# A change to a kernel

A Trainium2 kernel in Tile. Each change is traced through the code before it is run; then its result is given, and at the end why.

## The inputs

From the reference program:

~~~python
D_MODEL = 1024
BATCH = 1
SEQ = 512
DEPTH = 2
N_MIXERS = 2
S5_GROUP = 16
S5_GROUPS = D_MODEL // S5_GROUP
S5_STATE = 64
N_HEADS = 16
HEAD_DIM = D_MODEL // N_HEADS
IDX_HEADS = 8
IDX_DIM = 64
TOPK_MAX = 256
Q_BLOCK = 128
ROPE_THETA = 10000.0
D_FF = ((8 * D_MODEL // 3 + 255) // 256) * 256
N_S5 = (DEPTH + 1) // 2
N_DSA = DEPTH // 2
DSA_PROJ = 3 * D_MODEL + IDX_HEADS * IDX_DIM + IDX_DIM + IDX_HEADS
EPS = 1e-6
kernel_name = 'hybrid_s5_dsa_swiglu_trunk'
_drawn_inputs = setup_inputs
def setup_inputs(seed: int = 0) -> dict:
    key = jax.random.key(seed)
    ks = jax.random.split(key, 20)
    f32 = jnp.float32
    nrm = lambda k, shape, s: jax.random.normal(k, shape, f32) * s
    x = jax.random.normal(ks[0], (BATCH, SEQ, D_MODEL), f32)
    n_idx = jnp.arange(S5_STATE, dtype=f32)
    s5_lambda_re = -0.5 + nrm(ks[1], (N_S5, S5_GROUPS, S5_STATE), 0.01)
    s5_lambda_im = math.pi * n_idx[None, None, :] + nrm(ks[2], (N_S5, S5_GROUPS, S5_STATE), 0.01)
    s5_log_dt = jax.random.uniform(ks[3], (N_S5, S5_GROUPS), f32, math.log(1e-3), math.log(1e-1))
    s5_b_re = nrm(ks[4], (N_S5, S5_GROUPS, S5_STATE, S5_GROUP), (2 * S5_GROUP) ** -0.5)
    s5_b_im = nrm(ks[5], (N_S5, S5_GROUPS, S5_STATE, S5_GROUP), (2 * S5_GROUP) ** -0.5)
    s5_c_re = nrm(ks[6], (N_S5, S5_GROUPS, S5_GROUP, S5_STATE), (2 * S5_STATE) ** -0.5)
    s5_c_im = nrm(ks[7], (N_S5, S5_GROUPS, S5_GROUP, S5_STATE), (2 * S5_STATE) ** -0.5)
    s5_d = nrm(ks[8], (N_S5, D_MODEL), 1.0)
    s5_w_glu = nrm(ks[9], (N_S5, D_MODEL, 2 * D_MODEL), D_MODEL ** -0.5)
    dsa_w_in = nrm(ks[10], (N_DSA, D_MODEL, DSA_PROJ), D_MODEL ** -0.5)
    dsa_q_norm = 1.0 + nrm(ks[11], (N_DSA, HEAD_DIM), 0.02)
    dsa_k_norm = 1.0 + nrm(ks[12], (N_DSA, HEAD_DIM), 0.02)
    dsa_w_o = nrm(ks[13], (N_DSA, D_MODEL, D_MODEL), D_MODEL ** -0.5)
    ffn_w_gate_up = nrm(ks[14], (DEPTH, D_MODEL, 2 * D_FF), D_MODEL ** -0.5)
    ffn_w_down = nrm(ks[15], (DEPTH, D_FF, D_MODEL), D_FF ** -0.5)
    norm_mix = 1.0 + nrm(ks[16], (DEPTH, D_MODEL), 0.02)
    norm_ffn = 1.0 + nrm(ks[17], (DEPTH, D_MODEL), 0.02)
    return {'x': x, 's5_lambda_re': s5_lambda_re, 's5_lambda_im': s5_lambda_im, 's5_log_dt': s5_log_dt,
            's5_b_re': s5_b_re, 's5_b_im': s5_b_im, 's5_c_re': s5_c_re, 's5_c_im': s5_c_im,
            's5_d': s5_d, 's5_w_glu': s5_w_glu, 'dsa_w_in': dsa_w_in, 'dsa_q_norm': dsa_q_norm,
            'dsa_k_norm': dsa_k_norm, 'dsa_w_o': dsa_w_o, 'ffn_w_gate_up': ffn_w_gate_up,
            'ffn_w_down': ffn_w_down, 'norm_mix': norm_mix, 'norm_ffn': norm_ffn}
def setup_inputs(seed=0):
    import zlib
    import numpy as np
    out = dict(_drawn_inputs(seed))
    spreads = {}
    factors = {'s5_lambda_re': 8.0, 'dsa_q_norm': 8.0, 'dsa_k_norm': 8.0, 'norm_mix': 2.902}
    for name, (base, spread) in spreads.items():
        noise = np.random.default_rng([zlib.crc32(name.encode()), seed]).standard_normal(out[name].shape)
        drawn = base * np.exp(spread * noise) if base else spread * noise
        out[name] = jnp.asarray(drawn.astype(out[name].dtype))
    for name, factor in factors.items():
        out[name] = (out[name] * factor).astype(out[name].dtype)
    return out
~~~

## The kernel

This version passes the check below. Parts that the changes do not touch are left out, as marked.

~~~python
from contextlib import ExitStack
import numpy as np
import concourse.bass as bass
import concourse.tile as tile
from concourse import mybir
from concourse.masks import make_identity
from concourse._compat import with_exitstack
F32 = mybir.dt.float32
F32R = mybir.dt.float32r
BF16 = mybir.dt.bfloat16
I32 = mybir.dt.int32
AF = mybir.ActivationFunctionType
# ... lines 13 to 15 left out
P = 128
D = 1024
S = 512
KT = D // P
# ... lines 20 to 23 left out
G = 64
H16 = 16
SP = 64
GP = G // 2
T8 = 8
NCH = S // T8
UN = 8
UGP = GP // UN
# ... lines 32 to 41 left out
NH = 16
HD = 64
IH = 8
TOPK = 128
FILL = -1.0e30
GONE = -3.0e38
NEG = 2.0**100
NA = 15
NB = 4
def rope_consts():
    inv = (10000.0 ** (-np.arange(0, HD, 2) / HD)).astype(np.float32)
    ang = np.arange(S, dtype=np.float32)[:, None] * inv[None, :]
    cos = np.cos(ang).astype(np.float32)
# ... lines 55 to 68 stand in the diff
    def add(self, a, b, out=None):
        return self.tt(a, b, ALU.add, out)
    def sub(self, a, b, out=None):
        return self.tt(a, b, ALU.subtract, out)
# ... lines 73 to 85 stand in the diff
        n = self.ts(x, LOG2E, ROUND, ALU.mult, ALU.add)
        self.ts(n, -ROUND, None, ALU.add, out=n)
# ... lines 88 to 94 stand in the diff
        return self.stt(q, 1.0, ni.bitcast(F32), ALU.add, ALU.mult, out)
    def cos_sin(self, th):
        n = self.ts(th, TWO_PI, ROUND, ALU.mult, ALU.add)
        self.ts(n, -ROUND, None, ALU.add, out=n)
        r = self.stt(n, -PIO2[0], th, ALU.mult, ALU.add)
        self.stt(n, -PIO2[1], r, ALU.mult, ALU.add, r)
        self.stt(n, -PIO2[2], r, ALU.mult, ALU.add, r)
        r2 = self.mul(r, r)
        s = self.ts(r2, SINC[0], SINC[1], ALU.mult, ALU.add)
        k = self.ts(r2, COSC[0], COSC[1], ALU.mult, ALU.add)
        m = self.ts(n, 0.25, ROUND, ALU.mult, ALU.add)
        self.mul(s, r2, s)
        self.mul(k, r2, k)
# ... lines 108 to 114 left out
        self.ts(k, 1.0, None, ALU.add, out=k)
# ... lines 116 to 118 left out
        self.mul(sq, q, sq)
        c = self.mul(k, cq)
        t = self.mul(s, sq)
        s2 = self.mul(s, cq)
        t2 = self.mul(k, sq)
        return self.sub(c, t, c), self.add(s2, t2, s2)
    def cmul(self, ar, ai, br, bi, outr, outi, tmp):
        t1, t2, t3, t4 = tmp
        self.mul(ar, br, t1)
        self.mul(ai, bi, t2)
        self.mul(ar, bi, t3)
        self.mul(ai, br, t4)
        return self.sub(t1, t2, outr), self.add(t3, t4, outi)
class Trunk:
    def __init__(self, tc, ctx):
        self.tc, self.nc = tc, tc.nc
        nc = tc.nc
        self.cp = ctx.enter_context(tc.tile_pool(name="const", bufs=1))
        self.xp = ctx.enter_context(tc.tile_pool(name="xp", bufs=1))
        self.hp = ctx.enter_context(tc.tile_pool(name="hp", bufs=1))
        self.wp = ctx.enter_context(tc.tile_pool(name="wp", bufs=3))
        self.ap = ctx.enter_context(tc.tile_pool(name="ap", bufs=1))
        self.tp = ctx.enter_context(tc.tile_pool(name="tp", bufs=2))
        self.pp = ctx.enter_context(tc.tile_pool(name="pp", bufs=4, space=PSUM))
        self.ident = self.cp.tile([P, P], F32, name="ident")
        make_identity(nc, self.ident)
        self.ones = self.cp.tile([P, P], F32, name="ones")
        nc.vector.memset(self.ones, 1.0)
        self.mean = self.cp.tile([P, 1], F32, name="mean")
        nc.vector.memset(self.mean, 1.0 / D)
        self.mhalf = self.cp.tile([P, 8], F32, name="mhalf")
        nc.vector.memset(self.mhalf, -0.5)
        self.x = None
    def slot(self, tag, shape, name, dt=F32):
        return self.ap.tile(shape, dt, name=name, tag=tag)
    def scratch(self, k, shape, name, dt=F32):
        return self.xp.tile(shape, dt, name=name, tag=f"x{k}")
    def hslot(self, k, shape, name, dt=F32):
        return self.hp.tile(shape, dt, name=name, tag=f"h{k}")
    def tmp(self, tag, name=None):
        bufs = dict(A=2, B=2, ssq=1)[tag]
        return self.tp.tile([P, S], F32, name=name or tag, tag=tag, bufs=bufs)
    def acc(self):
        return self.pp.tile([P, S], F32, name="acc", bufs=4)
    def tr(self):
        return self.pp.tile([P, S], F32, name="tr", bufs=2)
    def lg(self):
        return self.pp.tile([P, S], F32, name="lg", bufs=2)
    def wblock(self, src, nk, cols, lo_engine=None):
        nc = self.nc
        raw_t = self.wp.tile([P, KT * P], F32, name="w_raw", bufs=2)
        hi_t = self.wp.tile([P, KT * P], F32R, name="w_hi", bufs=3)
        lo_t = self.wp.tile([P, KT * P], F32R, name="w_lo", bufs=3)
        raw, hi, lo = (t[:, : nk * cols] for t in (raw_t, hi_t, lo_t))
        v = "p (k c) -> p k c"
        nc.sync.dma_start(out=raw.rearrange(v, k=nk), in_=src)
        nc.scalar.activation(hi, raw, AF.Copy)
        if lo_engine is None:
            nc.vector.tensor_tensor(lo, raw, hi, op=ALU.subtract)
        else:
            lo_engine.tensor_tensor(lo, raw, hi, op=ALU.subtract)
        return hi.rearrange(v, k=nk), lo.rearrange(v, k=nk)
# ... lines 181 to 185 left out
    def norm_split(self, gain):
        nc = self.nc
        h = []
        ssq = self.tmp("ssq")
        for k in range(KT):
            hk = self.hslot(k, [P, 2, S], f"h{k}", F32R)
            nc.scalar.activation(hk[:, 0], self.x[k], AF.Copy, scale=gain[:, k : k + 1])
            nc.vector.scalar_tensor_tensor(
                hk[:, 1], self.x[k], gain[:, k : k + 1], hk[:, 0], op0=ALU.mult, op1=ALU.subtract)
            if k == 0:
                nc.scalar.activation(ssq, self.x[k], AF.Square)
            else:
                sq = self.tmp("A", "sq")
                nc.scalar.activation(sq, self.x[k], AF.Square)
                nc.vector.tensor_tensor(ssq, ssq, sq, op=ALU.add)
            h.append(hk)
        pr = self.tr()
        for t in range(TB):
            nc.tensor.matmul(pr[:, t : t + 1], lhsT=ssq[:, t * P : (t + 1) * P], rhs=self.mean, start=True, stop=True)
# ... lines 205 to 209 left out
    def rinv_bcast(self, rt):
        nc = self.nc
        diag = self.tmp("A", "diag")
        for t in range(TB):
            nc.vector.tensor_scalar(diag[:, t * P : (t + 1) * P], self.ident, rt[:, t : t + 1], None, op0=ALU.mult)
        pb = self.tr()
        nc.tensor.matmul(pb, lhsT=self.ones, rhs=diag, start=True, stop=True)
        rinv = self.tmp("ssq", "rinv")
        nc.vector.tensor_copy(rinv, pb)
        return rinv
    def ffn(self, gain, w_gu, w_dn):
# ... lines 221 to 226 left out
        for f in range(NA):
            a.append(("a", f))
        for f in range(NA, FT):
            a.append(("b", (f - NA) // 2, (f - NA) % 2))
        at, big = [], {}
        for f in range(FT):
            ps = []
            for off in (0, FF):
                whi, wlo = self.wblock(gu[:, :, off + f * P : off + (f + 1) * P], KT, P)
                pt = self.acc()
                for k in range(KT):
                    self.mm3(pt, whi[:, k], wlo[:, k], h[k], k == 0, k == KT - 1)
                ps.append(pt)
            g = self.tmp("A", "g")
            nc.vector.tensor_tensor(g, ps[0], rinv, op=ALU.mult)
            nc.scalar.activation(g, g, AF.Silu)
            u = self.tmp("B", "u")
            nc.vector.tensor_tensor(u, ps[1], rinv, op=ALU.mult)
            nc.vector.tensor_tensor(u, u, g, op=ALU.mult)
            if a[f][0] == "a":
                t = self.slot(f"a{f}", [P, 2, S], f"f{f}", F32R)
            else:
                _, i, j = a[f]
                if i not in big:
                    big[i] = self.slot(f"b{i}", [P, 2, 2, S], f"fb{i}", F32R)
                t = big[i][:, j]
            nc.scalar.activation(t[:, 0], u, AF.Copy)
            nc.vector.tensor_tensor(t[:, 1], u, t[:, 0], op=ALU.subtract)
            at.append(t)
        for d in range(KT):
            pt = self.acc()
# ... lines 258 to 262 left out
                    self.mm3(pt, whi[:, j], wlo[:, j], at[f], f == 0, f == FT - 1)
                f0 += n
            nc.vector.tensor_tensor(self.x[d], pt, self.x[d], op=ALU.add)
    def s5(self, gain_row, x_ap, lre, lim, ldt, b_re, b_im, c_re, c_im, d_ap, w_glu):
        nc = self.nc
        V, PL, AC, PE = nc.vector, nc.gpsimd, nc.scalar, nc.tensor
        ident = self.ident
        tc = self.tc
        wg = w_glu.rearrange("(k p) f -> p k f", p=P)
        st = ExitStack()
        sp = st.enter_context(tc.tile_pool(name="s5s", bufs=1, side="right"))
        U = [self.hslot(i, [P, 16, NCH], f"U{i}") for i in range(4)]
        def Ug(g):
# ... lines 276 to 290 stand in the diff
        lam = sp.tile([GP, 2, P], F32, name="lam")
        nc.sync.dma_start(out=lam[:, 0], in_=lre.rearrange("(gp g2) p -> gp (g2 p)", g2=2))
        nc.sync.dma_start(out=lam[:, 1], in_=lim.rearrange("(gp g2) p -> gp (g2 p)", g2=2))
        ldt2 = sp.tile([GP, 2], F32, name="ldt2")
        nc.sync.dma_start(out=ldt2, in_=ldt.rearrange("(gp g2) -> gp g2", g2=2))
# ... lines 296 to 302 stand in the diff
        for j in range(T8):
            t = self.slot(f"a{j}", [NCH, D], f"xc{j}")
# ... lines 305 to 321 stand in the diff
        PE.transpose(pp[:, 0:GP], lam[:, 0], ident[:GP, :GP])
        PE.transpose(pp[:, GP : 2 * GP], lam[:, 1], ident[:GP, :GP])
# ... lines 324 to 330 stand in the diff
        er = sm.exp(sm.mul(lr, dt))
        co, si = sm.cos_sin(sm.mul(li, dt))
        V.memset(pwr[:, 0], 1.0)
        V.memset(pwi[:, 0], 0.0)
        ar = sm.mul(er, co, pwr[:, 1])
        ai = sm.mul(er, si, pwi[:, 1])
        den = sm.mul(lr, lr, cm[0])
        d2 = sm.mul(li, li, cm[1])
        a1 = sm.ts(ar, -1.0, None, ALU.add)
        rd = sm.add(den, d2, cm[2])
        V.reciprocal(rd, rd)
        fr = sm.mul(a1, lr)
        t1 = sm.mul(ai, li, cm[0])
        fi = sm.mul(ai, lr)
        t2 = sm.mul(a1, li, cm[1])
        sm.add(fr, t1, fr)
# ... lines 347 to 401 stand in the diff
            AC.activation(junk, xc[j], AF.Square, accum_out=ss[:, j : j + 1])
# ... lines 403 to 410 stand in the diff
                    AC.activation(xn[:, :, j], i_, AF.Copy, scale=rj[:, j : j + 1])
                else:
                    V.tensor_scalar(xn[:, :, j], i_, rj[:, j : j + 1], None, op0=ALU.mult)
            pu = self.tr()
            for g in range(8):
                PE.transpose(pu[:, g * NCH : (g + 1) * NCH], xn[:, g].rearrange("p j h -> p (j h)"), ident[:NCH, :NCH])
            AC.activation(U[q // 2][:, (q % 2) * 8 : (q % 2 + 1) * 8].rearrange("p g c -> p (g c)"), pu, AF.Copy)
        NG = UGP * 2 * H16
        MM = []
        CZ = []
        for i in range(2):
            m = self.slot(f"a{10 + i}", [P, T8, NG], f"M{i}")
            PL.memset(m, 0.0)
            MM.append(m)
            cz = sp.tile([P, 2, UGP, 2, H16], F32, name=f"Cz{i}")
            PL.memset(cz, 0.0)
            CZ.append(cz)
        RT = self.scratch(7, [P, 2, UGP, NCH], "RT")
        PL.memset(RT, 0.0)
        y = []
# ... lines 431 to 450 stand in the diff
                pt = self.tr()
                for j in range(UGP):
# ... lines 453 to 462 stand in the diff
                for i in range(2):
                    PE.matmul(o, lhsT=W[:, i, j].rearrange("p s h -> p (s h)"),
                              rhs=cz[:, i, j].rearrange("p a b -> p (a b)"), start=i == 0, stop=i == 1)
            Kd = sp.tile([P, NG], F32, name="Kd", bufs=2)
            V.tensor_tensor(Kd, pk[:, :NG], Dd[:, u * NG : (u + 1) * NG], op=ALU.add)
            M = MM[u % 2]
            for i in range(T8):
                nc.sync.dma_start(out=M[0 : (i + 1) * H16, i], in_=Kd[(T8 - 1 - i) * H16 : P])
            E = self.tp.tile([P, 2, UGP, NCH], F32, name="E", tag="A")
            ES = self.tp.tile([P, 2, UGP, NCH], F32, name="ES", tag="B")
            PL.memset(E[:, 0, :, 0:1], 1.0)
            PL.memset(E[:, 1, :, 0:1], 0.0)
            for i in range(6):
                n = 1 << i
                sh = [P, 2, UGP, n]
                e1t = sp.tile([P, 2, UGP, NCH // 2], F32, name="e1")
                e2t = sp.tile([P, 2, UGP, NCH // 2], F32, name="e2")
                e1, e2 = e1t[:, :, :, :n], e2t[:, :, :, :n]
                mr = ephr[:, i, gs].unsqueeze(1).unsqueeze(3).to_broadcast(sh)
                mi = ephi[:, i, :, gs].unsqueeze(3).to_broadcast(sh)
                PL.tensor_tensor(e1, E[:, :, :, :n], mr, op=ALU.mult)
                PL.tensor_tensor(e2, E[:, ::-1, :, :n], mi, op=ALU.mult)
                PL.tensor_tensor(E[:, :, :, n : 2 * n], e1, e2, op=ALU.add)
            AC.activation(ES[:, 0], E[:, 1], AF.Copy)
            AC.activation(ES[:, 1], E[:, 1], AF.Copy, scale=-1.0)
            AC.activation(RT[:, u % 2, :, 1:], r8[:, gs].unsqueeze(2).to_broadcast([P, UGP, NCH - 1]), AF.Copy)
            return WT, M, E, ES
        def unit_scan(u, WT, M, E, ES):
            ps = self.lg()
            S4 = ps.rearrange("p (i g c) -> p i g c", i=2, g=UGP)
            for i in range(2):
                for j in range(UGP):
                    for g2 in range(2):
                        hs = slice(g2 * SP, (g2 + 1) * SP)
                        PE.matmul(S4[hs, i, j], lhsT=WT[:, i, j, hs], rhs=Ug((u * UGP + j) * 2 + g2),
                                  start=True, stop=True)
            sh = [P, 2, UGP, NCH]
            z1 = self.scratch(2, sh, "z1")
            z2 = self.scratch(3, sh, "z2")
            z = self.scratch(4, sh, "z")
            Eb = E[:, 0:1].to_broadcast(sh)
            V.tensor_tensor(z1, S4, Eb, op=ALU.mult)
            V.tensor_tensor(z2, S4[:, ::-1], ES, op=ALU.mult)
            V.tensor_tensor(z1, z1, z2, op=ALU.add)
            fl = "p i g c -> p (i g c)"
# ... lines 508 to 549 stand in the diff
            yk = self.slot(f"a{u}", [P, 2, S], f"y{u}", F32R)
            pv = pt.rearrange("p (i c) -> p i c", c=NCH)
            hi = yk[:, 0].rearrange("p (c i) -> p i c", i=T8)
            lo = yk[:, 1].rearrange("p (c i) -> p i c", i=T8)
            AC.activation(hi, pv, AF.Copy)
            V.tensor_tensor(lo, pv, hi, op=ALU.subtract)
            y.append(yk)
        part = []
        def glu_part(d):
            if d % 2 == 0:
                part.append(self.slot(f"b{d // 2}", [P, 2, 2, S], "part"))
            pd = part[d // 2][:, d % 2]
            for i, off in enumerate((0, D)):
                whi, wlo = self.wblock(wg[:, 0:KS, off + d * P : off + (d + 1) * P], KS, P)
                pt = self.acc()
                for k in range(KS):
# ... lines 566 to 573 stand in the diff
                for _ in range(-(-len(todo) // (UN - u))):
                    glu_part(todo.pop(0))
            unit_out(u, X, tab[1])
            tab = nxt
        xr = []
        xt = x_ap.rearrange("(t p) d -> p t d", p=P)
        for t in range(TB):
            r = self.slot(f"a{8 + t}", [P, D], f"xr{t}")
            nc.sync.dma_start(out=r, in_=xt[:, t])
            xr.append(r)
        self.x = []
        for k in range(KT):
            xk = self.xp.tile([P, S], F32, name=f"xk{k}", tag=f"x{k}")
            px = self.tr()
            for t in range(TB):
                PE.transpose(px[:, t * P : (t + 1) * P], xr[t][:, k * P : (k + 1) * P], ident)
            AC.activation(xk, px, AF.Copy)
            self.x.append(xk)
        for d in range(KT):
            ps = []
            for i, off in ((1, D), (0, 0)):
                whi, wlo = self.wblock(wg[:, KS:KT, off + d * P : off + (d + 1) * P], KT - KS, P)
                pt = self.acc()
                for k in range(KS, KT):
                    self.mm3(pt, whi[:, k - KS], wlo[:, k - KS], y[k], k == KS, k == KT - 1)
                ps.append(pt)
            sg = self.tmp("A", "sg")
            vl = self.tmp("B", "vl")
            V.tensor_tensor(sg, ps[0], part[d // 2][:, d % 2, 1], op=ALU.add)
            AC.activation(sg, sg, AF.Sigmoid)
            V.tensor_tensor(vl, ps[1], part[d // 2][:, d % 2, 0], op=ALU.add)
            V.tensor_tensor(vl, vl, sg, op=ALU.mult)
            V.tensor_tensor(self.x[d], self.x[d], vl, op=ALU.add)
        st.close()
    def rope(self, sp, out, src, tab, t, nh):
        nc = self.nc
        H = HD // 2
        cosb = tab[:, t, 0:HD].unsqueeze(1).to_broadcast([P, nh, HD])
        a = sp.tile([P, S], F32, name="rope_a")[:, : nh * HD].rearrange("p (h d) -> p h d", d=HD)
        b = sp.tile([P, S], F32, name="rope_b")[:, : nh * HD].rearrange("p (h d) -> p h d", d=HD)
        nc.vector.tensor_tensor(a, src, cosb, op=ALU.mult)
        for lo, hi in ((0, H), (H, 0)):
            nc.vector.tensor_tensor(
                b[:, :, lo : lo + H], src[:, :, hi : hi + H],
                tab[:, t, HD + lo : HD + lo + H].unsqueeze(1).to_broadcast([P, nh, H]), op=ALU.mult)
        nc.vector.tensor_tensor(out, a, b, op=ALU.add)
    def dsa(self, gain, w_in, qg, kg, w_o, rope_ap):
        nc, tc = self.nc, self.tc
        V, PL, AC, PE = nc.vector, nc.gpsimd, nc.scalar, nc.tensor
# ... lines 623 to 625 left out
        sp = st.enter_context(tc.tile_pool(name="dsas", bufs=1, side="right", reuse_waits="tile"))
        h, rt = self.norm_split(gain)
        rtab = self.slot("b1", [P, 3, TB, 2 * HD], "rtab")
        nc.scalar.dma_start(out=rtab[:, 0], in_=rope_ap.rearrange("(t p) c -> p t c", p=P))
        H = HD // 2
        for i, g in ((1, qg), (2, kg)):
            gbt = sp.tile([P, HD], F32, name=f"rope_g{i}")
            nc.scalar.dma_start(out=gbt, in_=g.rearrange("(o d) -> o d", o=1).to_broadcast([P, HD]))
            for dst, src in ((slice(0, HD), slice(0, HD)), (slice(HD, HD + H), slice(H, HD)),
                             (slice(HD + H, 2 * HD), slice(0, H))):
                n = dst.stop - dst.start
                V.tensor_tensor(rtab[:, i, :, dst], rtab[:, 0, :, dst],
                                gbt[:, src].unsqueeze(1).to_broadcast([P, TB, n]), op=ALU.mult)
        itab, qtab, ktab = rtab[:, 0], rtab[:, 1], rtab[:, 2]
        negi = sp.tile([P, P], BF16, name="negi")
        V.tensor_scalar(negi, self.ident, NEG, None, op0=ALU.mult)
        masks = [sp.tile([P, (b + 1) * P], BF16, name=f"mask{b}") for b in range(TB)]
        V.memset(masks[0], 0.0)
        PL.affine_select(out=masks[0], in_=masks[0], compare_op=ALU.is_ge, fill=-1.0, base=0,
                         pattern=[[-1, P]], channel_multiplier=1)
        r2 = sp.tile([P, TB], F32, name="r2")
        V.tensor_tensor(r2, rt, rt, op=ALU.mult)
# ... lines 648 to 652 left out
        qT2 = [self.slot(f"a{i}", [P, 2, S], f"qT{i}") for i in range(4)]
        kT2 = [self.slot(f"a{4 + i}", [P, 2, S], f"kT{i}") for i in range(4)]
        qT = [qT2[i // 2][:, i % 2] for i in range(8)]
        kT = [kT2[i // 2][:, i % 2] for i in range(8)]
        vv = [self.slot(f"a{8 + t}", [P, D], f"v{t}") for t in range(TB)]
        qi2 = [self.slot(f"a{12 + i}", [P, 2, S], f"qiT{i}") for i in range(2)]
        qiT = [qi2[i // 2][:, i % 2] for i in range(4)]
        kiT = self.slot("a14", [P, S], "kiT")
        sco = self.slot("b0", [P, 2048], "sco")
        def project(c0, n):
            pts = [self.acc() for _ in range(TB)]
            for k0 in range(0, KT, 2):
                whi, wlo = self.wblock(win[:, k0 : k0 + 2, c0 : c0 + n], 2, n, PL)
                for t in range(TB):
                    ts = slice(t * P, (t + 1) * P)
                    for j in range(2):
                        k = k0 + j
                        for i, (l, w) in enumerate(((0, whi), (1, whi), (0, wlo))):
                            PE.matmul(pts[t][:, :n], lhsT=h[k][:, l, ts], rhs=w[:, j],
                                      start=(k == 0 and i == 0), stop=(k == KT - 1 and i == 2))
            return pts
        def head_norm(src, nh, t, out):
            sqv = self.tmp("A", "hn_sq")[:, : nh * HD].rearrange("p (h d) -> p h d", d=HD)
            AC.activation(sqv, src, AF.Square)
            ms = sp.tile([P, 8], F32, name="hn_ms", bufs=2)
            V.reduce_sum(ms[:, :nh], sqv, axis=AX.X)
            V.tensor_scalar(ms[:, :nh], ms[:, :nh], r2[:, t : t + 1], EPS, op0=ALU.mult, op1=ALU.add)
            pw = sp.tile([P, 8], F32, name="hn_pw", bufs=2)
            PL.tensor_tensor(pw[:, :nh], ms[:, :nh], self.mhalf[:, :nh], op=ALU.pow)
            V.tensor_scalar(out, pw[:, :nh], rt[:, t : t + 1], None, op0=ALU.mult)
# ... lines 683 to 717 left out
        def score(b):
            L = (b + 1) * P
            sc = scores[b - 1]
            for i in range(IH):
                hs = slice((i % 2) * HD, (i % 2 + 1) * HD)
# ... lines 723 to 728 left out
                else:
                    V.scalar_tensor_tensor(sc, rl[:, :L], wi[:, b, i : i + 1], sc, op0=ALU.mult, op1=ALU.add)
            PL.affine_select(out=sc[:, b * P : L], in_=sc[:, b * P : L], compare_op=ALU.is_ge, fill=FILL,
                             base=0, pattern=[[-1, P]], channel_multiplier=1)
        def select(b):
            sc = scores[b - 1]
            for r in range(TOPK // 8):
                m8 = sp.tile([P, 8], F32, name="m8", bufs=4)
                V.max(m8, sc)
                V.match_replace(out=sc, in_to_replace=m8, in_values=sc, imm_value=GONE)
            V.tensor_scalar(masks[b], sc, GONE / 2, -1.0, op0=ALU.is_gt, op1=ALU.mult)
        def qkv(half):
            pk = project(D + half * 512, 512)
            for t in range(TB):
                fk = sp.tile([P, 8], F32, name="fk", bufs=2)
                head_norm(hv(pk[t], 8), 8, t, fk)
                ro = self.tmp("B", "rope_o")
                self.rope(sp, hv(ro, 8), hv(pk[t], 8), ktab, t, 8)
                V.tensor_tensor(hv(ro, 8), hv(ro, 8), fk.unsqueeze(2).to_broadcast([P, 8, HD]), op=ALU.mult)
                put_T(ro, kT[half * 4 : half * 4 + 4], t)
            pq = project(half * 512, 512)
            for t in range(TB):
# ... lines 751 to 753 left out
                ro = self.tmp("B", "rope_o")
                self.rope(sp, hv(ro, 8), hv(pq[t], 8), qtab, t, 8)
                put_T(ro, qT[half * 4 : half * 4 + 4], t)
            pv = project(2 * D + half * 512, 512)
            for t in range(TB):
                AC.activation(vv[t][:, half * 512 : (half + 1) * 512], pv[t], AF.Copy, scale=rt[:, t : t + 1])
        oo = []
        def make_o():
            big = [self.slot(t, [P, 2, 2, S], "o" + t, F32R) for t in ("b2", "b3", "b0")]
            for i in range(6):
                oo.append(big[i // 2][:, i % 2])
            for i in range(2):
                oo.append(self.slot(f"a{12 + i}", [P, 2, S], f"oa{i}", F32R))
        def attend(half, b):
            L = (b + 1) * P
            po = self.acc()
            rs = sp.tile([P, 8], F32, name="rs", bufs=2)
            for i in range(8):
                hh = half * 8 + i
                hs = slice((hh % 2) * HD, (hh % 2 + 1) * HD)
                sc = sq_[:, b, hh : hh + 1]
                pl = self.lg()
                PE.matmul(pl[:, :L], lhsT=qT[hh // 2][hs, b * P : L], rhs=kT[hh // 2][hs, :L], start=True, stop=False)
                PE.matmul(pl[:, :L], lhsT=negi, rhs=masks[b], start=False, stop=True)
                mx = sp.tile([P, 1], F32, name="mx", bufs=4)
                V.reduce_max(mx, pl[:, :L], axis=AX.X)
                nm = sp.tile([P, 1], F32, name="nm", bufs=4)
                V.tensor_scalar(nm, mx, sc, -1.0, op0=ALU.mult, op1=ALU.mult)
                pe = sp.tile([P, S], F32, name="pe", bufs=2)
                sm = sp.tile([P, 1], F32, name="sm", bufs=4)
                AC.activation(pe[:, :L], pl[:, :L], AF.Exp, bias=nm, scale=sc, accum_out=sm)
                V.reciprocal(rs[:, i : i + 1], sm)
                pt = self.tr()
                for j in range(b + 1):
                    PE.transpose(pt[:, j * P : (j + 1) * P], pe[:, j * P : (j + 1) * P], self.ident)
                pT = sp.tile([P, S], F32, name="pT", bufs=2)
                AC.activation(pT[:, :L], pt[:, :L], AF.Copy)
                for j in range(b + 1):
                    PE.matmul(po[:, i * HD : (i + 1) * HD], lhsT=pT[:, j * P : (j + 1) * P],
                              rhs=vv[j][:, hh * HD : (hh + 1) * HD], start=(j == 0), stop=(j == b))
            ot = self.tmp("A", "ot")
            V.tensor_tensor(hv(ot, 8), hv(po, 8), rs.unsqueeze(2).to_broadcast([P, 8, HD]), op=ALU.mult)
            pt = self.tr()
            for i in range(4):
                PE.transpose(pt[:, i * P : (i + 1) * P], ot[:, i * P : (i + 1) * P], self.ident)
            sl = slice(b * P, (b + 1) * P)
            for i in range(4):
                o = oo[half * 4 + i]
                AC.activation(o[:, 0, sl], pt[:, i * P : (i + 1) * P], AF.Copy)
                V.tensor_tensor(o[:, 1, sl], pt[:, i * P : (i + 1) * P], o[:, 0, sl], op=ALU.subtract)
        def out_proj(half):
            for d in range(KT):
                whi, wlo = self.wblock(wo[:, half * 4 : half * 4 + 4, d * P : (d + 1) * P], 4, P)
                pt = self.acc()
# ... lines 808 to 824 left out
    def store(self, out):
        nc = self.nc
        ov = out.rearrange("(t p) d -> p t d", p=P)
        for k in range(KT):
            pt = self.tr()
            for t in range(TB):
                nc.tensor.transpose(pt[:, t * P : (t + 1) * P], self.x[k][:, t * P : (t + 1) * P], self.ident)
            o = self.tmp("A", "o")
            nc.scalar.activation(o, pt, AF.Copy)
            nc.sync.dma_start(out=ov[:, :, k * P : (k + 1) * P], in_=o.rearrange("p (t c) -> p t c", c=P))
@with_exitstack
def kernel_body(
    ctx, tc, x, lre, lim, ldt, b_re, b_im, c_re, c_im, d_skip, w_glu, w_in, qg, kg, w_o, w_gu, w_dn,
    norm_mix, norm_ffn, rope_tab, out,
# ... lines 839 to 852 stand in the diff
    m.store(out[0])
_INS = [
    "x", "s5_lambda_re", "s5_lambda_im", "s5_log_dt", "s5_b_re", "s5_b_im", "s5_c_re", "s5_c_im", "s5_d",
    "s5_w_glu", "dsa_w_in", "dsa_q_norm", "dsa_k_norm", "dsa_w_o", "ffn_w_gate_up", "ffn_w_down", "norm_mix",
    "norm_ffn",
]
_OUTS = [((1, 512, 1024), "float32")]
def kernel(**inputs):
    import numpy as _np
    import concourse.bacc as _bacc
    import concourse.tile as _tile
    from concourse import mybir as _mybir
    from concourse.bass_utils import run_bass_kernel_spmd as _run
# ... lines 866 to 869 left out
    for name, a in named.items():
        arrays[f"in_{name}_dram"] = a
        args.append(nc.dram_tensor(f"in_{name}_dram", a.shape, _mybir.dt.from_np(a.dtype), kind="ExternalInput").ap())
    for i, (shape, dtype) in enumerate(_OUTS):
        dt = _mybir.dt.from_np(_np.dtype(dtype))
        args.append(nc.dram_tensor(f"out_{i}_dram", shape, dt, kind="ExternalOutput").ap())
# ... lines 876 to 879 left out
~~~

## The check

Each version is built for the chip and then run in the instruction-level simulator with its race detector on. The run must end, and the outputs must be finite and agree with the reference within bounds. A version can fail by a data race, a semaphore race, a deadlock, NaN or inf, wrong values, a read of memory that it has not written, or a refusal by the build. The simulator fills memory that was never written with NaN and refuses most reads of bytes that still belong to an earlier tile. Tile gives a tile its slot at its first write; tiles of one tag take their slots in the order in which the code first writes them, while other ready work may be reordered; a deadlock over slots is found when the kernel is built.

## Change 1, to the kernel above

~~~diff
--- before.py
+++ after.py
@@ -55,14 +55,14 @@
     sin = np.sin(ang).astype(np.float32)
     return np.concatenate([cos, cos, -sin, sin], axis=1)
 class Small:
-    def __init__(self, nc, pool, shape, tag):
-        self.nc, self.pool, self.shape, self.tag, self.n = nc, pool, list(shape), tag, 0
+    def __init__(self, eng, pool, shape, tag):
+        self.eng, self.pool, self.shape, self.tag, self.n = eng, pool, list(shape), tag, 0
     def new(self, dt=F32):
         self.n += 1
         return self.pool.tile(self.shape, dt, name=f"{self.tag}{self.n}")
     def tt(self, a, b, op, out=None):
         out = self.new() if out is None else out
-        self.nc.vector.tensor_tensor(out, a, b, op=op)
+        self.eng.tensor_tensor(out, a, b, op=op)
         return out
     def mul(self, a, b, out=None):
         return self.tt(a, b, ALU.mult, out)
@@ -73,13 +73,13 @@
     def ts(self, a, s1, s2, op0, op1=None, out=None):
         out = self.new() if out is None else out
         if op1 is None:
-            self.nc.vector.tensor_scalar(out, a, s1, None, op0=op0)
+            self.eng.tensor_scalar(out, a, s1, None, op0=op0)
         else:
-            self.nc.vector.tensor_scalar(out, a, s1, s2, op0=op0, op1=op1)
+            self.eng.tensor_scalar(out, a, s1, s2, op0=op0, op1=op1)
         return out
     def stt(self, a, s, b, op0, op1, out=None):
         out = self.new() if out is None else out
-        self.nc.vector.scalar_tensor_tensor(out, a, s, b, op0=op0, op1=op1)
+        self.eng.scalar_tensor_tensor(out, a, s, b, op0=op0, op1=op1)
         return out
     def exp(self, x, out=None):
         x = self.ts(x, -87.0, 88.0, ALU.max, ALU.min)
@@ -88,7 +88,7 @@
         r = self.stt(n, -LN2_HI, x, ALU.mult, ALU.add, x)
         self.stt(n, -LN2_LO, r, ALU.mult, ALU.add, r)
         ni = self.new(I32)
-        self.nc.vector.tensor_scalar(ni, n, 8388608.0, 127.0 * 8388608.0, op0=ALU.mult, op1=ALU.add)
+        self.eng.tensor_scalar(ni, n, 8388608.0, 127.0 * 8388608.0, op0=ALU.mult, op1=ALU.add)
         q = self.ts(r, EXPC[0], None, ALU.mult, out=n)
         for cf in EXPC[1:] + (1.0,):
             self.stt(q, cf, r, ALU.add, ALU.mult, q)
@@ -276,15 +276,17 @@
             return U[g // 16][:, g % 16]
         hB = self.hslot(4, [P, 2, GP, H16], "hB")
         hC = self.hslot(5, [P, 2, GP, H16], "hC")
-        hE = self.hslot(6, [P, 2, GP, H16], "hE")
-        Br, Bd = hB[:, 0], hB[:, 1]
-        Bs, Cr = hC[:, 0], hC[:, 1]
-        Cd, Cs = hE[:, 0], hE[:, 1]
+        Br, Bd, Bs = hB[:, 0], hB[:, 1], hC[:, 0]
+        pst = [hC[:, 1].rearrange("p g h -> p (g h)").rearrange("p (k g) -> p k g", k=T8),
+               self.tmp("ssq", "psti").rearrange("p (k g) -> p k g", k=T8)]
+        Cst = self.hslot(6, [P, G, H16], "Cst")
+        Csw = sp.tile([P, G, H16], F32, name="Csw")
         Dd = self.hslot(7, [P, D], "Dd")
-        nCi = sp.tile([P, GP, H16], F32, name="nCi")
         pwr = sp.tile([P, 9, GP], F32, name="pwr")
         pwi = sp.tile([P, 9, GP], F32, name="pwi")
-        pws = sp.tile([P, 9, GP], F32, name="pws")
+        qr = sp.tile([P, T8, GP], F32, name="qr")
+        qi = sp.tile([P, T8, GP], F32, name="qi")
+        qs = sp.tile([P, T8, GP], F32, name="qs")
         ephr = sp.tile([P, 6, GP], F32, name="ephr")
         ephi = sp.tile([P, 6, 2, GP], F32, name="ephi")
         r8 = sp.tile([P, GP], F32, name="r8")
@@ -296,7 +298,7 @@
         bst = []
         for i, a in enumerate((b_re, b_im)):
             t = self.slot(f"b{i}", [GP, P, H16], f"braw{i}")
-            nc.scalar.dma_start(out=t, in_=a.rearrange("(gp g2) p h -> gp (g2 p) h", g2=2))
+            nc.sync.dma_start(out=t, in_=a.rearrange("(gp g2) p h -> gp (g2 p) h", g2=2))
             bst.append(t)
         xc = []
         xv = x_ap.rearrange("(c j) d -> c j d", j=T8)
@@ -305,17 +307,15 @@
             nc.sync.dma_start(out=t, in_=xv[:, j])
             xc.append(t)
         gb = self.slot("a12", [P, GP, 2, H16], "gb")
-        nc.scalar.dma_start(out=gb.rearrange("p a b c -> p (a b c)"),
-                            in_=gain_row.rearrange("(o d) -> o d", o=1).to_broadcast([P, D]))
-        cst = []
-        for i, a in enumerate((c_re, c_im)):
-            t = self.scratch(5 + i, [P, 4, 2, SP], f"craw{i}")
-            av = a.rearrange("(gh gl g2) h p -> gh g2 gl h p", gl=8, g2=2)
-            for gh in range(4):
-                for g2 in range(2):
-                    nc.scalar.dma_start(out=t[:, gh, g2], in_=av[gh, g2])
-            cst.append(t)
-        nc.scalar.dma_start(out=Dd, in_=d_ap.rearrange("(o d) -> o d", o=1).to_broadcast([P, D]))
+        nc.sync.dma_start(out=gb.rearrange("p a b c -> p (a b c)"),
+                          in_=gain_row.rearrange("(o d) -> o d", o=1).to_broadcast([P, D]))
+        craw = self.slot("b2", [P, 8, 3, SP], "craw")
+        for i, a in ((0, c_re), (1, c_im), (2, c_re)):
+            nc.sync.dma_start(out=craw[:, :, i], in_=a.rearrange("g h p -> (g h) p").rearrange("(q r) p -> r q p", q=8))
+        nc.sync.dma_start(out=Dd, in_=d_ap.rearrange("(o d) -> o d", o=1).to_broadcast([P, D]))
+        sgn = sp.tile([P, 1], F32, name="sgn")
+        V.memset(sgn[:SP], 1.0)
+        V.memset(sgn[SP:], -1.0)
         ldb = sp.tile([GP, 2, SP], F32, name="ldb")
         V.tensor_copy(ldb, ldt2.unsqueeze(2).to_broadcast([GP, 2, SP]))
         pp = self.tr()
@@ -324,7 +324,7 @@
         PE.transpose(pp[:, 2 * GP : 3 * GP], ldb.rearrange("p a b -> p (a b)"), ident[:GP, :GP])
         prm = sp.tile([P, 3, GP], F32, name="prm")
         V.tensor_copy(prm.rearrange("p a b -> p (a b)"), pp[:, : 3 * GP])
-        sm = Small(nc, sp, [P, GP], "sm")
+        sm = Small(V, sp, [P, GP], "sm")
         cm = [sm.new() for _ in range(4)]
         lr, li = prm[:, 0], prm[:, 1]
         dt = sm.exp(prm[:, 2])
@@ -347,55 +347,56 @@
         sm.sub(fi, t2, fi)
         sm.mul(fr, rd, fr)
         sm.mul(fi, rd, fi)
+        pwt = self.scratch(3, [P, 4, 4, GP], "pwt")
         for k0, n in ((1, 1), (2, 2), (4, 4)):
-            sc = Small(nc, sp, [P, n, GP], f"pw{n}_")
-            tmp = [sc.new() for _ in range(4)]
+            sc = Small(V, sp, [P, n, GP], f"pw{n}_")
+            tmp = [pwt[:, i, :n] for i in range(4)]
             mr = pwr[:, k0].unsqueeze(1).to_broadcast([P, n, GP])
             mi = pwi[:, k0].unsqueeze(1).to_broadcast([P, n, GP])
             sc.cmul(pwr[:, 1 : 1 + n], pwi[:, 1 : 1 + n], mr, mi,
                     pwr[:, k0 + 1 : k0 + 1 + n], pwi[:, k0 + 1 : k0 + 1 + n], tmp)
-        V.tensor_tensor(pws, pwr, pwi, op=ALU.add)
-        bg = []
-        for i in range(2):
+        sc = Small(V, sp, [P, T8, GP], "qf")
+        qt = self.scratch(4, [P, 2, T8, GP], "qt")
+        q3 = self.scratch(3, [P, 2, T8, GP], "q3")
+        sc.cmul(pwr[:, 0:T8], pwi[:, 0:T8], fr.unsqueeze(1).to_broadcast([P, T8, GP]),
+                fi.unsqueeze(1).to_broadcast([P, T8, GP]), qr, qi, [qt[:, 0], qt[:, 1], qs, q3[:, 0]])
+        V.tensor_tensor(qs, qr, qi, op=ALU.add)
+        bi = self.scratch(2, [P, GP, H16], "bi")
+        for i, t in ((0, Br), (1, bi)):
             pb = self.tr()
             for h in range(H16):
                 PE.transpose(pb[:, h * GP : (h + 1) * GP], bst[i][:, :, h], ident[:GP, :GP])
-            t = self.scratch(2 + i, [P, GP, H16], f"bg{i}")
             for g2 in range(2):
                 hs = slice(g2 * SP, (g2 + 1) * SP)
                 V.tensor_tensor(t[hs], pb[hs].rearrange("p (h g) -> p g h", h=H16), gb[hs, :, g2], op=ALU.mult)
-            bg.append(t)
-        q1 = self.scratch(0, [P, GP, H16], "bq1")
-        q2 = self.scratch(1, [P, GP, H16], "bq2")
-        frb = fr.unsqueeze(2).to_broadcast([P, GP, H16])
-        fib = fi.unsqueeze(2).to_broadcast([P, GP, H16])
-        V.tensor_tensor(q1, bg[0], frb, op=ALU.mult)
-        V.tensor_tensor(q2, bg[1], fib, op=ALU.mult)
-        V.tensor_tensor(Br, q1, q2, op=ALU.subtract)
-        V.tensor_tensor(q1, bg[1], frb, op=ALU.mult)
-        V.tensor_tensor(q2, bg[0], fib, op=ALU.mult)
-        V.tensor_tensor(q1, q1, q2, op=ALU.add)
-        V.tensor_tensor(Bs, Br, q1, op=ALU.add)
-        V.tensor_tensor(Bd, q1, Br, op=ALU.subtract)
-        pc = [self.tr(), self.tr()]
+        V.tensor_tensor(Bs, Br, bi, op=ALU.add)
+        V.tensor_tensor(Bd, bi, Br, op=ALU.subtract)
+        e = er
+        for i in range(3):
+            e = sm.mul(e, e, r8 if i == 2 else e)
+        sg = Small(PL, sp, [P, GP], "sg")
+        cg = [sg.new() for _ in range(4)]
+        for i in range(3):
+            co, si = sg.cmul(co, si, co, si, ephr[:, 0] if i == 2 else co, ephi[:, 0, 1] if i == 2 else si, cg)
+        for i in range(1, 6):
+            sg.cmul(ephr[:, i - 1], ephi[:, i - 1, 1], ephr[:, i - 1], ephi[:, i - 1, 1], ephr[:, i], ephi[:, i, 1], cg)
+        PL.tensor_scalar(ephi[:, :, 0], ephi[:, :, 1], -1.0, None, op0=ALU.mult)
+        for q in range(0, 8, 4):
+            for i, t in ((0, Cst), (1, Csw)):
+                pc = self.tr()
+                for k in range(4):
+                    PE.transpose(pc[:, k * P : (k + 1) * P], craw[:, q + k, i : i + 2].rearrange("p a b -> p (a b)"), ident)
+                AC.activation(t[:, q * 8 : (q + 4) * 8].rearrange("p g h -> p (g h)"), pc, AF.Copy, scale=sgn)
         for i in range(2):
-            for q in range(4):
-                PE.transpose(pc[i][:, q * P : (q + 1) * P], cst[i][:, q].rearrange("p a b -> p (a b)"), ident)
-            AC.activation((Cr, nCi)[i], pc[i].rearrange("p (g h) -> p g h", h=H16), AF.Copy, scale=(1.0, -1.0)[i])
-        V.tensor_tensor(Cd, Cr, nCi, op=ALU.add)
-        V.tensor_tensor(Cs, Cr, nCi, op=ALU.subtract)
+            for g2 in range(2):
+                src = slice(g2 * SP, (g2 + 1) * SP)
+                dst = slice(i * SP, (i + 1) * SP)
+                AC.activation(pst[0][dst, :, g2::2], pwr[src, 1 : 1 + T8], AF.Copy)
+                AC.activation(pst[1][dst, :, g2::2], pwi[src, 1 : 1 + T8], AF.Copy, scale=(-1.0, 1.0)[i])
         V.tensor_tensor(Dd, Dd, gb.rearrange("p a b c -> p (a b c)"), op=ALU.mult)
         dv = Dd.rearrange("p (g h) -> p g h", h=H16)
         PL.affine_select(out=dv, in_=dv, compare_op=ALU.is_equal, fill=0.0, base=-(P - H16),
                          pattern=[[0, G], [-1, H16]], channel_multiplier=1)
-        e = er
-        for i in range(3):
-            e = sm.mul(e, e, r8 if i == 2 else e)
-        for i in range(3):
-            co, si = sm.cmul(co, si, co, si, ephr[:, 0] if i == 2 else co, ephi[:, 0, 1] if i == 2 else si, cm)
-        for i in range(1, 6):
-            sm.cmul(ephr[:, i - 1], ephi[:, i - 1, 1], ephr[:, i - 1], ephi[:, i - 1, 1], ephr[:, i], ephi[:, i, 1], cm)
-        V.tensor_scalar(ephi[:, :, 0], ephi[:, :, 1], -1.0, None, op0=ALU.mult)
         ss = sp.tile([NCH, T8], F32, name="ss")
         for j in range(T8):
             junk = self.slot("a14", [NCH, D], "junk")
@@ -403,8 +404,8 @@
         V.tensor_scalar(ss, ss, 1.0 / D, EPS, op0=ALU.mult, op1=ALU.add)
         rj = sp.tile([NCH, T8], F32, name="rj")
         PL.tensor_tensor(rj, ss, self.mhalf[:NCH, :T8], op=ALU.pow)
-        for q in range(8):
-            xn = self.slot(("a13", "a14")[q % 2], [NCH, 8, T8, H16], "xn")
+        def tokens(q):
+            xn = self.slot(("b0", "b1")[q % 2], [NCH, 8, T8, H16], "xn")
             for j in range(T8):
                 i_ = xc[j][:, q * P : (q + 1) * P].rearrange("p (g h) -> p g h", h=H16)
                 if j % 2:
@@ -431,20 +432,17 @@
         sh4 = [P, UGP, T8, H16]
         def unit_tables(u):
             gs = slice(u * UGP, (u + 1) * UGP)
-            def pw(t, lo, rev):
-                v = t[:, lo : lo + T8, gs]
-                if rev:
-                    v = v[:, ::-1]
-                return v.rearrange("p k g -> p g k").unsqueeze(3).to_broadcast(sh4)
+            def pw(t):
+                return t[:, ::-1, gs].rearrange("p k g -> p g k").unsqueeze(3).to_broadcast(sh4)
             def tb(t):
                 return t[:, gs].unsqueeze(2).to_broadcast(sh4)
             W = self.slot(f"a{8 + u % 2}", [P, 2, UGP, T8, H16], "W")
             k1 = self.scratch(0, sh4, "k1")
             k2 = self.scratch(1, sh4, "k2")
-            V.tensor_tensor(k1, tb(Br), pw(pws, 0, True), op=ALU.mult)
-            V.tensor_tensor(k2, tb(Bs), pw(pwi, 0, True), op=ALU.mult)
+            V.tensor_tensor(k1, tb(Br), pw(qs), op=ALU.mult)
+            V.tensor_tensor(k2, tb(Bs), pw(qi), op=ALU.mult)
             V.tensor_tensor(W[:, 0], k1, k2, op=ALU.subtract)
-            V.tensor_tensor(k2, tb(Bd), pw(pwr, 0, True), op=ALU.mult)
+            V.tensor_tensor(k2, tb(Bd), pw(qr), op=ALU.mult)
             V.tensor_tensor(W[:, 1], k1, k2, op=ALU.add)
             WT = self.slot("a12", [P, 2, UGP, P], "WT")
             for i in range(2):
@@ -453,10 +451,10 @@
                     PE.transpose(pt[:, j * P : (j + 1) * P], W[:, i, j].rearrange("p s h -> p (s h)"), ident)
                 AC.activation(WT[:, i].rearrange("p a b -> p (a b)"), pt, AF.Copy)
             cz = CZ[u % 2]
-            for i, src in enumerate((Cr, nCi)):
+            for i in range(2):
                 for g2 in range(2):
-                    hs = slice(g2 * SP, (g2 + 1) * SP)
-                    AC.activation(cz[hs, i, :, g2], src[hs, gs], AF.Copy)
+                    AC.activation(cz[g2 * SP : (g2 + 1) * SP, i, :, g2],
+                                  Cst[i * SP : (i + 1) * SP, u * 8 + g2 : u * 8 + 8 : 2], AF.Copy)
             pk = self.tr()
             for j in range(UGP):
                 o = pk[:, j * 2 * H16 : (j + 1) * 2 * H16]
@@ -508,42 +506,41 @@
             for i in range(2):
                 V.tensor_tensor_scan(z[:, i].rearrange("p g c -> p (g c)"), RT[:, u % 2].rearrange("p g c -> p (g c)"),
                                      z1[:, i].rearrange("p g c -> p (g c)"), 0.0, ALU.mult, ALU.add)
-            X = self.scratch(5 + u % 2, sh, "X")
+            X = self.scratch(5 + u % 2, [P, UGP, 2, NCH], "X")
             PL.memset(X[:, :, :, 0:1], 0.0)
             z1 = self.scratch(2, sh, "z1")
             z2 = self.scratch(3, sh, "z2")
             V.tensor_tensor(z1, z, Eb, op=ALU.mult)
             V.tensor_tensor(z2, z[:, ::-1], ES[:, ::-1], op=ALU.mult)
-            V.tensor_tensor(X[:, :, :, 1:], z1[:, :, :, : NCH - 1], z2[:, :, :, : NCH - 1], op=ALU.add)
+            for i in range(2):
+                for g2 in range(2):
+                    hs = slice(g2 * SP, (g2 + 1) * SP)
+                    V.tensor_tensor(X[i * SP : (i + 1) * SP, :, g2, 1:], z1[hs, i, :, : NCH - 1],
+                                    z2[hs, i, :, : NCH - 1], op=ALU.add)
             return X
         def unit_out(u, X, M):
-            gs = slice(u * UGP, (u + 1) * UGP)
-            def pw(t):
-                return t[:, 1 : 1 + T8, gs].rearrange("p k g -> p g k").unsqueeze(3).to_broadcast(sh4)
-            def tb(t):
-                return t[:, gs].unsqueeze(2).to_broadcast(sh4)
-            VV = self.slot("a13", [P, 2, UGP, T8, H16], "VV")
-            k1 = self.scratch(0, sh4, "k1")
-            k2 = self.scratch(1, sh4, "k2")
-            V.tensor_tensor(k1, tb(Cr), pw(pws), op=ALU.mult)
-            V.tensor_tensor(k2, tb(Cs), pw(pwi), op=ALU.mult)
-            V.tensor_tensor(VV[:, 0], k1, k2, op=ALU.subtract)
-            V.tensor_tensor(k2, tb(Cd), pw(pwr), op=ALU.mult)
-            V.tensor_tensor(VV[:, 1], k2, k1, op=ALU.subtract)
+            VV = self.slot("a13", [P, 8, T8, H16], "VV")
             Mv = M.rearrange("p i (g h) -> p i g h", h=H16)
-            pys = [self.acc(), self.acc()]
-            for j in range(UGP):
-                for g2 in range(2):
-                    hs = slice(g2 * SP, (g2 + 1) * SP)
-                    o = pys[g2][:NCH, j * P : (j + 1) * P]
-                    PE.matmul(o, lhsT=Ug((u * UGP + j) * 2 + g2), rhs=Mv[:, :, j * 2 + g2], start=True, stop=False)
-                    for i in range(2):
-                        PE.matmul(o, lhsT=X[hs, i, j], rhs=VV[hs, i, j].rearrange("p i h -> p (i h)"),
-                                  start=False, stop=i == 1)
             yg = self.slot("a14", [NCH, T8, 8, H16], "yg")
-            for g2 in range(2):
-                AC.activation(yg[:, :, g2::2].rearrange("p i g h -> p g i h"),
-                              pys[g2][:NCH].rearrange("p (g i h) -> p g i h", g=UGP, i=T8), AF.Gelu_apprx_tanh)
+            for b in range(2):
+                g0 = u * 8 + b * 4
+                v = VV[:, b * 4 : b * 4 + 4]
+                def tb(t):
+                    return t[:, g0 : g0 + 4].unsqueeze(2).to_broadcast(sh4)
+                def pw(t):
+                    return t[:, :, g0 : g0 + 4].rearrange("p k g -> p g k").unsqueeze(3).to_broadcast(sh4)
+                k2 = self.scratch(1, sh4, "k2")
+                V.tensor_tensor(v, tb(Cst), pw(pst[0]), op=ALU.mult)
+                V.tensor_tensor(k2, tb(Csw), pw(pst[1]), op=ALU.mult)
+                V.tensor_tensor(v, v, k2, op=ALU.add)
+                py = self.acc()
+                for j in range(4):
+                    o = py[:NCH, j * P : (j + 1) * P]
+                    PE.matmul(o, lhsT=Ug(g0 + j), rhs=Mv[:, :, b * 4 + j], start=True, stop=False)
+                    PE.matmul(o, lhsT=X[:, b * 2 + j // 2, j % 2], rhs=v[:, j].rearrange("p i h -> p (i h)"),
+                              start=False, stop=True)
+                AC.activation(yg[:, :, b * 4 : b * 4 + 4].rearrange("p i g h -> p g i h"),
+                              py[:NCH].rearrange("p (g i h) -> p g i h", g=4, i=T8), AF.Gelu_apprx_tanh)
             pt = self.tr()
             for i in range(T8):
                 PE.transpose(pt[:, i * NCH : (i + 1) * NCH], yg[:, i].rearrange("p g h -> p (g h)"), ident[:NCH, :NCH])
@@ -566,8 +563,11 @@
                     self.mm3(pt, whi[:, k], wlo[:, k], y[k], k == 0, k == KS - 1)
                 AC.activation(pd[:, i], pt, AF.Copy)
         todo = list(range(KT))
+        tokens(0)
         tab = unit_tables(0)
         for u in range(UN):
+            if u + 1 < UN:
+                tokens(u + 1)
             nxt = unit_tables(u + 1) if u + 1 < UN else None
             X = unit_scan(u, *tab)
             if u >= KS:
@@ -839,14 +839,14 @@
 ):
     nc = tc.nc
     m = Trunk(tc, ctx)
+    m.s5(norm_mix[0], x[0], lre[0], lim[0], ldt[0], b_re[0], b_im[0], c_re[0], c_im[0], d_skip[0], w_glu[0])
     grow = m.cp.tile([3 * KT, P], F32, name="grow")
     for i, a in enumerate((norm_ffn[0], norm_mix[1], norm_ffn[1])):
-        nc.scalar.dma_start(out=grow[i * KT : (i + 1) * KT], in_=a.rearrange("(k p) -> k p", p=P))
+        nc.sync.dma_start(out=grow[i * KT : (i + 1) * KT], in_=a.rearrange("(k p) -> k p", p=P))
     gains = m.cp.tile([P, 3 * KT], F32, name="gains")
     pg = m.tr()
     nc.tensor.transpose(pg[:, : 3 * KT], grow, m.ident[: 3 * KT, : 3 * KT])
     nc.vector.tensor_copy(gains, pg[:, : 3 * KT])
-    m.s5(norm_mix[0], x[0], lre[0], lim[0], ldt[0], b_re[0], b_im[0], c_re[0], c_im[0], d_skip[0], w_glu[0])
     m.ffn(gains[:, 0:KT], w_gu[0], w_dn[0])
     m.dsa(gains[:, KT : 2 * KT], w_in[0], qg[0], kg[0], w_o[0], rope_tab)
     m.ffn(gains[:, 2 * KT : 3 * KT], w_gu[1], w_dn[1])
~~~

### Trace

1. Hunks in order.
 - `Small` takes an engine instead of `nc`.
 - `hE`, `nCi` and `pws` go. `Cst` (tag h6), `Csw`, `qr`, `qi`, `qs` and `pst` (half of `hC`, plus tag ssq) come in.
 - Loads move from the scalar queue to sync. `craw` goes into tag b2, and `sgn` is new.
 - Power tables use `pwt` (x3). `f` is folded into `qr/qi` with temporaries on x4 and x3, and `bi` takes x2.
 - The rotation powers move to gpsimd (`sg`). `Cst/Csw` come from stacked transposes, and `pst` from ACT copies.
 - The loop `for q in range(8)` becomes `tokens(q)`, with `xn` in b0/b1.
 - `unit_tables` reads `qs/qi/qr`, and `cz` reads `Cst`.
 - `X` becomes [P, UGP, 2, NCH] with stacked halves. `unit_out` uses one 128-row matmul with `X` per group, with one `acc` per half.
 - The main loop calls `tokens(0)`, then `tokens(u + 1)` inside iteration u.
 - `grow` and `gains` follow `m.s5`.

2. `craw`: the view `"(q r) p -> r q p"` with q=8 puts row q*128+r on partition r, so r = (g%8)*16+h and q = g//8. The tile takes 8*3*64*4 = 6144 B; b2 also serves `part` at 2*2*512*4 = 8192 B, so it fits. Transposing `craw[:, q + k, i : i + 2]` gives rows [re; im] for i=0 and [im; re] for i=1. With `sgn`, Cst = [Cr; -Ci] and Csw = [Ci; -Cr]. The slices `q * 8 : (q + 4) * 8` are 0:32 and 32:64, each 512 columns like `pc`. All of `Cst` and `Csw` is written.

3. Is the output table right? With P = pr + i*pi, the top row must be Cr*pr - Ci*pi and the bottom -Cr*pi - Ci*pr. `pst[0]` is pr in both halves. `pst[1]` has scale -1.0 on top and 1.0 below, so Cst*pst0 + Csw*pst1 gives exactly those rows. `[dst, :, g2::2]` with g2 = 0, 1 and both i covers all 64 groups and 128 partitions.

4. Is W right after folding? W[0] = Br(qr+qi) - (Br+Bi)qi = Br*qr - Bi*qi, and W[1] = Br(qr+qi) + (Bi-Br)qr = Br*qi + Bi*qr. `qs` serves as a cmul temporary first and is rewritten by `V.tensor_tensor(qs, qr, qi, op=ALU.add)` before its use. In `cz`, i=0 reads Cr and i=1 reads -Ci, with columns u*8+g2 step 2, four entries = UGP. The values agree.

5. Operands. `sg` issues only tensor_tensor and tensor_scalar on SBUF tiles, so the rule that GpSimd has no PSUM access is kept. In `unit_scan`, `z1[hs, ...]` and `z2[hs, ...]` start in the same quadrant, which satisfies the Trainium skill's VectorE page on two SBUF inputs; only the output shifts. Scratch shapes pwt, qt, q3, bi and X are each 512 fp32, the size of the old ones.

6. Space in pool `s5s`: out go nCi 2048, pws 1152 and the `pw` temporaries 4*(1+2+4)*128 = 3584. In come Csw 4096, q tables 3072, cg 512 and sgn. Growth is about 0.9 KiB, and the total cannot be formed from the printed lines.

7. Slots of the token inputs. `t = self.slot(f"a{j}", [NCH, D], f"xc{j}")` puts xc0..xc7 in a0..a7, and pool `ap` has bufs=1. `tokens(q)` reads `xc[j][:, q * P : (q + 1) * P]` for every j, so each xc tile is last read by tokens(7). That call is now made in iteration u = 6.
 Who else takes a0..a7? `unit_out` has `yk = self.slot(f"a{u}", [P, 2, S], f"y{u}", F32R)`, so y0 takes a0 in iteration 0. Before the change all eight token passes preceded the loop. Now the first write of y0 must wait for tokens(7).

8. Can the scheduler escape by running tokens(2)..tokens(7) ahead of y0's write? Those passes need xn slots b0/b1 and a PSUM tile from `self.tr()`, with bufs=2. Order of the `tr` tag:
 - iteration 0: tokens(1) `pu`; unit_tables(1) transposes and `pk`; unit_out(0) `pt`.
 - iteration 1: tokens(2) `pu`; unit_tables(2) transposes and `pk`; unit_out(1) `pt`.
 - iteration 2: tokens(3) `pu`, and so on.
 The readers of unit_out(0)'s `pt` are `AC.activation(hi, pv, AF.Copy)` and the subtract into `lo`, both writing y0. So that `pt` keeps one tr slot until a0 is free. In iteration 1 the other slot still cycles: tokens(2), unit_tables(2) and then unit_out(1)'s `pt` take it in turn. That `pt` is read only by writes into y1, whose tag a1 is held by xc1.

9. Both tr slots are then held. tokens(3)'s `pu` comes later in the same tag's order, so it cannot overtake unit_out(1)'s `pt`. Chain: `pu` of tokens(3) waits for a tr slot; that waits for y0 or y1; those wait for xc0/xc1 to be released; that waits for tokens(7), whose `pu` follows tokens(3)'s in tag order. This is a closed cycle, independent of engine timing.

10. Does anything release xc0 earlier? A release depends on all accessors of the tile, tokens(7) included, and no copy of xc is made. Even j go to one engine and odd j to the other, but every j is read in each pass. Nothing breaks the cycle.

11. Another tag pair: `part` takes b0/b1 through `glu_part` while `xn` uses them too. Whether a `part` precedes tokens(7) depends on `KS`, whose line is left out. The first cycle does not need it.

12. Remaining places. `tmp("ssq", "psti")` is next rewritten by the ffn's norm, after its last reader. `grow` after `s5` is still written before `gains` is used. Neither adds a fault.

13. Weighing: the arithmetic traced in steps 2 to 4 agrees. The slot cycle of steps 7 to 9 is certain on every schedule and is met when Tile allocates slots at build, before any value is computed. The forecast is a deadlock over a0/a1 and the two `tr` banks.

Verdict before the run: it deadlocks (chance of passing: 4 in 100).

### Result

The version deadlocked.

~~~text
DeadlockException: Deadlock detected!
Tile xr2_2189 (needed by I-2190, InstDMACopy from kernel.py::582) is waiting for a slot of tag 'a10' of pool 'ap' (bufs=1); all of that tag's slots are held by M0_435.
Tile xr3_2191 (needed by I-2192, InstDMACopy from kernel.py::582) is waiting for a slot of tag 'a11' of pool 'ap' (bufs=1); all of that tag's slots are held by M1_439.
Tile xn_1253 (needed by I-1255, InstActivation from kernel.py::412) is waiting for a slot of tag 'b1' of pool 'ap' (bufs=1); all of that tag's slots are held by xn_899.
Tile w_hi_1450 (needed by I-1453, InstActivation from kernel.py::175) is waiting for a slot of tag 'w_hi' (without tag= or offset=, a tile's tag is its name) of pool 'wp' (bufs=3); all of that tag's slots are held by w_hi_1390, w_hi_1410, w_hi_1430.
Tile w_raw_1667 (needed by I-1670, InstDMACopy from kernel.py::174) is waiting for a slot of tag 'w_raw' (without tag= or offset=, a tile's tag is its name) of pool 'wp' (bufs=2); all of that tag's slots are held by w_raw_1449, w_raw_1647.
Tile y0_719 (needed by I-720, InstActivation from kernel.py::551) is waiting for a slot of tag 'a0' of pool 'ap' (bufs=1); all of that tag's slots are held by xc0_117.
Tile X_1636 (needed by I-1637, InstMemset from kernel.py::510) is waiting for a slot of tag 'x6' of pool 'xp' (bufs=1); all of that tag's slots are held by X_1201.
Tile tr_908 (needed by I-909, InstMatmult from kernel.py::417) is waiting for a slot of tag 'tr' (without tag= or offset=, a tile's tag is its name) of pool 'pp' (bufs=2); all of that tag's slots are held by tr_710, tr_887.
Tile y1_896 (needed by I-897, InstActivation from kernel.py::551) is waiting for a slot of tag 'a1' of pool 'ap' (bufs=1); all of that tag's slots are held by xc1_119.
Tile E_1316 (needed by I-1318, InstMemset from kernel.py::471) is waiting for a slot of tag 'A' of pool 'tp' (bufs=2); all of that tag's slots are held by E_1139, E_962.
[cut]
~~~

## Trying a fix

Step 7 found it: y0_719 waits for a0 held by xc0_117, y1_896 for a1 held by xc1_119, while tr_908 needs tr_710 or tr_887. The printed message is cut. Passes 1 to 7 must precede unit_out(0), which also puts them before every `part` in b0/b1.

~~~diff
--- before.py
+++ after.py
@@ -566,7 +566,7 @@
         tokens(0)
         tab = unit_tables(0)
+        for q in range(1, UN):
+            tokens(q)
         for u in range(UN):
-            if u + 1 < UN:
-                tokens(u + 1)
             nxt = unit_tables(u + 1) if u + 1 < UN else None
             X = unit_scan(u, *tab)
~~~

Every xc tile now has its last reader before y0, and tokens(7) precedes every `part` in b0/b1. Each `pu` is emptied into U, whose slot is already open, so both tr slots keep cycling. No tile or byte is added. The remaining risk is a fault that the deadlock hid: a race or wrong values in the stacked tables. Their traced arithmetic agrees, so passing is likelier. Chance of passing: 82 in 100.

The patched version passed the check.

The run confirms that the move clears the deadlock and that space and values hold; the patched version was not run on a chip. It cures the fault and gives up interleaving passes 1 to 7 with the units. "Passes 1 to 7 must precede unit_out(0)" is too strong: one held `tr` slot leaves the other cycling, so preceding `unit_out(1)` would break this cycle. The `part` link was not tested alone.

## Why change 1 failed

The deciding rule comes from the setting of the check: tiles of one tag are first written in code order, so a later `pu` cannot pass an earlier `pt`, and here both `tr` slots are held by a `pt` whose readers wait for a slot. Before the change, the loop `for q in range(8)` stood before the unit loop, so every input tile had met its last reader before an output asked for its slot.

On a chip. The build stops while the instructions are being ordered, so no program exists and nothing reaches a chip.

The trace in hindsight. Steps 7 to 9 decided it, and the message bears out the link from `y0` to `xc0` and the two held `tr` slots.

The recounts hold: 6144 B for `craw`, and about 0.9 KiB growth (7684 B in, 6784 B out). The patched version passed, so that growth fits.

Step 11 rested on the unprinted `KS` and stayed open. The ids make a second cycle likely: `w_hi_1390` follows `E_1316`, which suggests that `glu_part` begins in iteration 4. `part` would then take `b0` before `tokens(6)` asks for it. No printed line of the message shows `part`, and no run tested this alone. The patched version does not have it, since all tokens precede any `glu_part`.

To carry over. When a producer loop is moved into a consumer loop, find the last reader of each input whose tag has no slot to spare, and check whether an output that reuses the tag is written earlier in the code. Then check whether the remaining producers share a tag with tiles that wait for such an output, and whether those tiles can hold all of that tag's slots.
